# A change to a kernel

A Trainium2 kernel in Tile. Each change is traced through the code before it is run; then its result is given, and at the end why.

## The inputs

From the reference program:

~~~python
D_MODEL = 1024
BATCH = 1
SEQ = 2048
DEPTH = 1
DEC_BATCH = 8
DEC_SEQ = 4
PAST_LEN = 16384
PAGE_SIZE = 128
N_META = 16
S5_WIDTH = D_MODEL // 2
S5_GROUP = 16
S5_GROUPS = S5_WIDTH // S5_GROUP
S5_STATE = 64
GDN_HEADS = 4
GDN_DK = 128
GDN_DV = 128
GDN_KW = GDN_HEADS * GDN_DK
GDN_VW = GDN_HEADS * GDN_DV
QKV_W = 2 * GDN_KW + GDN_VW
CONV_W = 4
CHUNK = 64
D_FF = ((8 * D_MODEL + 3 * 256 - 1) // (3 * 256)) * 256
IN_W = S5_WIDTH + QKV_W + GDN_VW + 2 * GDN_HEADS + 2 * D_MODEL
EPS = 1e-6
kernel_name = "hybrid_s5_gated_deltanet_step"
F32 = jnp.float32
~~~

The reference program's inputs, by name, type and shape:

~~~text
x_prompt: float32 [1, 2048, 1024]
x_sample: float32 [8, 4, 1024]
state_s5_re: float32 [1, 8, 32, 64]
state_s5_im: float32 [1, 8, 32, 64]
state_gdn: float32 [1, 8, 4, 128, 128]
state_conv: float32 [1, 8, 3, 1536]
meta_tokens: float32 [16, 1024]
norm_mix_pre: float32 [1, 1024]
norm_mix_post: float32 [1, 1024]
norm_ffn_pre: float32 [1, 1024]
norm_ffn_post: float32 [1, 1024]
w_in: float32 [1, 1024, 4616]
s5_A_re: float32 [1, 32, 64]
s5_A_im: float32 [1, 32, 64]
s5_B_re: float32 [1, 32, 64, 16]
s5_B_im: float32 [1, 32, 64, 16]
s5_C_re: float32 [1, 32, 16, 64]
s5_C_im: float32 [1, 32, 16, 64]
s5_log_dt: float32 [1, 32]
s5_D: float32 [1, 512]
w_s5_glu_a: float32 [1, 512, 1024]
w_s5_glu_b: float32 [1, 512, 1024]
gdn_conv_w: float32 [1, 4, 1536]
gdn_A_log: float32 [1, 4]
gdn_dt_bias: float32 [1, 4]
gdn_norm: float32 [1, 128]
w_gdn_out: float32 [1, 512, 1024]
w_out: float32 [1, 1024, 1024]
w_ffn_gate: float32 [1, 1024, 2816]
w_ffn_up: float32 [1, 1024, 2816]
w_ffn_down: float32 [1, 2816, 1024]
~~~

## The kernel

This version passes the check below. Parts that the changes do not touch are left out, as marked.

~~~python
import math
from contextlib import ExitStack
import concourse.bass as bass
import concourse.tile as tile
from concourse import mybir
F32 = mybir.dt.float32
F32R = mybir.dt.float32r
I32 = mybir.dt.int32
BF16 = mybir.dt.bfloat16
AF = mybir.ActivationFunctionType
OP = mybir.AluOpType
PSUM = bass.MemoryType.PSUM
P = 128
D = 1024
NM = 16
SEQ = 2048
NB = 4
BLK = SEQ // NB
NSQ = 8
TS = 4
SMP = NSQ * TS
H = 4
FF = 2816
# ... lines 24 to 26 left out
NL = (NM + SEQ) // 8
UW = NL + 16
YW = NL + 8
SPC = 64
QW = SPC + SEQ
# ... lines 32 to 36 left out
PW = 560
CW = 592
def ap_of(t, off, dims):
    return bass.AP(tensor=t.tensor, offset=t.offset + off, ap=[list(d) for d in dims])
class Trunk:
    def __init__(self, ctx, tc, io, upto=99):
        self.ctx, self.tc, self.nc, self.io = ctx, tc, tc.nc, io
# ... lines 44 to 49 left out
    def pool(self, name, bufs, stack=None, **kw):
        return (stack or self.ctx).enter_context(self.tc.tile_pool(name=name, bufs=bufs, **kw))
    def c2(self, name):
        return self.cv.tile([P, CW], F32, tag="c2", bufs=self.nc2, name=name)
    def g2(self, name):
        return self.gd.tile([P, H, P], F32, tag="g2", bufs=8, name=name)
# ... lines 56 to 70 left out
    def exp(self, out, x, tag):
# ... lines 72 to 82 left out
        cs = [1.0 / math.factorial(i) for i in range(8)]
        v.tensor_scalar(n, r, cs[7], None, op0=OP.mult)
        for i in range(6, 0, -1):
            v.scalar_tensor_tensor(n, n, cs[i], r, op0=OP.add, op1=OP.mult)
# ... lines 87 to 93 stand in the diff
        for src, c0, c1, a in parts:
            dst = raw[:, c0:c1]
            if a:
                dst = dst.rearrange("p (a m) -> p a m", a=a)
# ... lines 98 to 106 stand in the diff
        kt = k // P
        return ap_of(w, c0, [[n, P], [P * n, kt], [1, m]])
    def mm3(self, ps, wh, wl, xh, xl, first, last):
        t = self.nc.tensor
        t.matmul(ps, wh, xh, start=first, stop=False)
        t.matmul(ps, wh, xl, start=False, stop=False)
        t.matmul(ps, wl, xh, start=False, stop=last)
    def constants(self):
# ... lines 115 to 123 stand in the diff
        nc.vector.tensor_scalar(self.ident, jp, 0.0, None, op0=OP.is_equal)
        self.triu = c.tile([P, P], F32, name="triu")
# ... lines 126 to 129 left out
        perm = self.small.tile([P, P], F32, tag="permn", bufs=1, name="permn")
        nc.vector.tensor_scalar(self.perm, jp, 64.0, None, op0=OP.is_equal)
        nc.vector.tensor_scalar(perm, jp, -64.0, None, op0=OP.is_equal)
# ... lines 133 to 144 stand in the diff
        nc.sync.dma_start(self.cw, ap_of(self.io["gdn_conv_w"], 0, [[1, P], [1536, 4], [P, 12]]))
        self.alog = c.tile([P, H], F32, name="alog")
        nc.sync.dma_start(self.alog, ap_of(self.io["gdn_A_log"], 0, [[0, P], [1, H]]))
        self.dtb = c.tile([P, H], F32, name="dtb")
        nc.sync.dma_start(self.dtb, ap_of(self.io["gdn_dt_bias"], 0, [[0, P], [1, H]]))
# ... lines 150 to 152 left out
    def load_tokens(self, b, meta):
        nc, io = self.nc, self.io
        xp, xs, mt = io["x_prompt"], io["x_sample"], io["meta_tokens"]
        for i in range(5 if b == 0 else 4):
            t = self.tm.tile([P, D], F32, tag="tm", name="xt")
            if meta and b == 0:
# ... lines 159 to 162 left out
                nc.sync.dma_start(t[n0:n1], ap_of(xp, (P * i - NM + n0) * D, [[D, n1 - n0], [1, D]]))
                if i == 4:
                    nc.sync.dma_start(t[NM:NM + SMP], xs)
                yield t, P if i < 4 else NM + SMP, P * i
            elif i < 4:
                nc.sync.dma_start(t, ap_of(xp, (BLK * b + P * i) * D, [[D, P], [1, D]]))
                yield t, P, P * i
            else:
                nc.sync.dma_start(t[0:SMP], xs)
                yield t, SMP, BLK
    def rstd_of(self, tiles, tag):
# ... lines 174 to 177 left out
        if any(r < P for _, r, _ in tiles):
            nc.vector.memset(ss, 1.0)
        for i, (t, r, _) in enumerate(tiles):
# ... lines 181 to 189 left out
            y = t if inplace else self.tm.tile([P, D], F32, tag="tm", name="xn")
            nc.vector.tensor_scalar(y[:r], t[:r], rs[:r, i:i + 1], None, op0=OP.mult)
            ys.append((y, r, c))
        c0 = tiles[0][2]
# ... lines 194 to 215 left out
    def proj(self, ps, wh, wl, xh, xl, m, c0, c1, kts=8, koff=0, first=True, last=True):
# ... lines 217 to 221 left out
    def p1_setup(self):
        nc, io = self.nc, self.io
        z = self.const.tile([P, 64], F32, name="zero")
        nc.vector.memset(z, 0.0)
        self.zero = z
        for m in range(4):
            for s, c in ((4, NL), (0, NL + 8)):
                nc.sync.dma_start(self.u_d[P * m:P * m + P, s:s + 4, c:c + 8],
                                  z[:, 0:32].rearrange("p (s n) -> p s n", s=4))
        for m in range(12):
            nc.sync.dma_start(ap_of(self.qkv_d, m * P * QW + NM, [[QW, P], [1, 16]]), z[:, 0:16])
        sts = []
        for i in range(2):
            st = self.tm.tile([P, D], F32, tag="tm", name="stc")[:24, :768]
            nc.sync.dma_start(st, io["state_conv"].rearrange("o b j w -> (o b j) w")[:, 768 * i:768 * i + 768])
            sts.append(st)
        self.stT = self.p1c.tile([P, 12, NSQ, 3], F32, name="stT")
        for m in range(12):
            ps = self.pt.tile([P, BLK], F32, tag="pt", name="pst")
            nc.tensor.transpose(ps[:, 0:24], sts[m // 6][:, m % 6 * P:(m % 6 + 1) * P], self.ident[:24, :24])
            nc.scalar.activation(self.stT[:, m].rearrange("p b j -> p (b j)"), ps[:, 0:24], AF.Copy)
        self.carry = [self.p1c.tile([P, 12, 3], F32, name=f"carry{i}") for i in range(2)]
        nc.vector.memset(self.carry[0], 0.0)
        self.cvo = self.p1c.tile([P, 12, 9, 3], F32, name="cvo")
    def colgroups(self, width):
        return [(0, width // 2), (width // 2, width)] if width > BLK else [(0, width)]
    def p1_u(self, b, m, xh, xl, w):
        nc = self.nc
        width = PW if b == 0 else BLK
# ... lines 251 to 253 left out
        for c0, c1 in self.colgroups(width):
            ps = self.pm.tile([P, BLK], F32, tag="pm", name="psu")[:, :c1 - c0]
# ... lines 256 to 267 left out
    def p1_qkv(self, b, m, xh, xl, w_):
        nc = self.nc
        width = PW if b == 0 else BLK
        np_ = NM + BLK if b == 0 else BLK
        raw = self.c2("raw")
# ... lines 273 to 277 left out
        for c0, c1 in self.colgroups(width):
            ps = self.pm.tile([P, BLK], F32, tag="pm", name="psq")[:, :c1 - c0]
# ... lines 280 to 312 left out
    def gdn_setup(self):
        nc, c = self.nc, self.const
        ii = c.tile([SPC, SPC], I32, name="ii")
        ip = c.tile([SPC, 1], I32, name="ip")
        idf = c.tile([SPC, SPC], F32, name="idf")
        idp = c.tile([SPC, 1], F32, name="idp")
        nc.gpsimd.iota(ii, pattern=[[1, SPC]], base=0, channel_multiplier=0)
        nc.gpsimd.iota(ip, pattern=[[0, 1]], base=0, channel_multiplier=1)
        for t, o, by_col in ((ii, idf, True), (ip, idp, False)):
            for a, sh in ((0, 4), (32, 2)):
                sl = (slice(None), slice(a, a + 32)) if by_col else (slice(a, a + 32), slice(None))
                nc.vector.tensor_scalar(t[sl], t[sl], sh, None, op0=OP.logical_shift_right)
            nc.vector.tensor_copy(o, t)
        self.seg = c.tile([SPC, SPC], F32, name="seg")
        nc.vector.tensor_scalar(self.seg, idf, idp[:, 0:1], None, op0=OP.is_equal)
        self.triu_s = c.tile([SPC, SPC], F32, name="triu_s")
        nc.vector.tensor_mul(self.triu_s, self.seg, self.triu[:SPC, :SPC])
        self.mlo_s = c.tile([SPC, SPC], F32, name="mlo_s")
        nc.vector.tensor_mul(self.mlo_s, self.seg, self.mlo[:SPC, :SPC])
        for nm in ("gc", "beta", "egc", "ekd", "egl", "c1", "cv_", "gg"):
            setattr(self, nm, c.tile([P, 17, H], F32, name="k_" + nm))
        self.egls = c.tile([P, NSQ, H], F32, name="egls")
        raw = c.tile([P, 8, 8], F32, name="abr")
        self.abh = c.tile([P, 64], F32R, name="abh")
        self.abl = c.tile([P, 64], F32R, name="abl")
        nc.sync.dma_start(raw, self.wcols(self.w_in, C_AB, 8))
        r = raw.rearrange("p a b -> p (a b)")
        nc.scalar.activation(self.abh, r, AF.Copy)
        nc.vector.tensor_sub(self.abl, r, self.abh.bitcast(F32))
        self.U = [self.gd.tile([P, H, P], F32, name=f"U{i}") for i in range(2)]
        self.T6 = [self.gd.tile([SPC, H, SPC], F32, name=f"T6{i}") for i in range(2)]
        for u in self.U + self.T6:
            nc.gpsimd.memset(u, 0.0)
        self.S = [self.gd.tile([P, H, P], F32, name=f"S{i}") for i in range(2)]
# ... lines 347 to 349 left out
    def p1_ab(self, b, xh, xl):
        nc, v = self.nc, self.nc.vector
        width = PW if b == 0 else BLK
        ab = self.c2("ab")[:8, :PW]
        for c0, c1 in self.colgroups(width):
            ps = self.pm.tile([P, BLK], F32, tag="pm", name="psa")[:8, :c1 - c0]
# ... lines 356 to 373 left out
        sl = slice(i0, i0 + n)
        sh = [P, 5, H]
# ... lines 376 to 385 left out
        cs = [2.0 / (2 * i + 1) for i in range(9)]
        v.tensor_scalar(pl, s2, cs[8], None, op0=OP.mult)
        for i in range(7, 0, -1):
            v.scalar_tensor_tensor(pl, pl, cs[i], s2, op0=OP.add, op1=OP.mult)
        v.scalar_tensor_tensor(pl, pl, cs[0], s, op0=OP.add, op1=OP.mult)
# ... lines 391 to 393 left out
        v.tensor_scalar(self.beta[:, sl], xa, 0.5, 0.5, op0=OP.mult, op1=OP.add)
# ... lines 395 to 401 left out
        if b == 0:
# ... lines 403 to 410 left out
            gs = self.small.tile([SPC, NSQ, H], F32, tag="gs", bufs=1, name="gs")
            v.tensor_tensor(gs, self.seg[:, 32:SPC:4, None].to_broadcast([SPC, NSQ, H]),
                            gg[:SPC, 0:1].to_broadcast([SPC, NSQ, H]), op=OP.mult)
            nc.tensor.matmul(pt[:, 384:416], self.ones[:SPC], gs.rearrange("p a b -> p (a b)"),
                             start=True, stop=True)
            ge = self.small.tile([P, 32], F32, tag="ge", bufs=1, name="ge")
# ... lines 417 to 420 left out
            nc.sync.dma_start(ap_of(self.gct_d, 0, [[P, H], [1, SPC]]), gt)
# ... lines 422 to 425 left out
        nc.sync.dma_start(ap_of(self.gct_d, (i0 + off) * H * P, [[P, m], [1, P]]), gt)
        v.tensor_sub(e, gl, self.gc[:, sl])
# ... lines 428 to 442 stand in the diff
        n = len(ch)
        i0 = ch[0][0]
        ssk = self.small.tile([P, 5, H], F32, tag="ssk", bufs=1, name="ssk")
        v.memset(ssk, 1.0)
        zs = []
# ... lines 448 to 454 stand in the diff
            dj = self.gd.tile([P, P], F32, tag="dj", bufs=1, name="dj")[:nt, :nt]
            for h in range(H):
                v.scalar_tensor_tensor(dj, ps[:, h], 1.0, self.ident[:nt, :nt], op0=OP.mult, op1=OP.mult,
                                       accum_out=ssk[:nt, i, h:h + 1])
            z = self.g2("Z")[:nt, :, :nt]
# ... lines 460 to 468 left out
            for h in range(H):
                v.scalar_tensor_tensor(z[:, h], z[:, h], rb[:nt, h:h + 1], msk, op0=OP.mult, op1=OP.mult)
            nc.sync.dma_start(ap_of(self.m_d, ci * P * H * P, [[H * P, nt], [P, H], [1, nt]]), z)
            yield
    def gdn_beta(self, chunks, v):
        nc = self.nc
        m = self.tm.tile([P, D], F32, tag="tm", name="bm").rearrange("p (a b) -> p a b", a=32)
        t = self.tm.tile([P, D], F32, tag="tm", name="bt").rearrange("p (a b) -> p a b", a=32)
        w = self.gd.tile([P, 256], F32, tag="bw", bufs=1, name="bw")
        np_ = 0
        for ci, nt, _ in chunks:
            for h in range(H):
                k = nt // 32
                nc.sync.dma_start(m[np_:np_ + k], ap_of(self.m_d, ci * P * H * P + h * P,
                                                        [[32 * H * P + 32, k], [H * P, 32], [1, 32]]))
                np_ += k
        yield
        v.tensor_scalar(t[:np_], m[:np_], -1.0, None, op0=OP.mult)
        v.memset(t[:np_].rearrange("p a b -> p (a b)")[:, 0:1024:33], 1.0)
        for j in range(1, 31):
            r = 31 - j
            wv = w[:np_, :r * j].rearrange("p (a b) -> p a b", a=r)
            v.tensor_tensor(wv, m[:np_, j + 1:, j:j + 1].to_broadcast([np_, r, j]),
                            t[:np_, j:j + 1, :j].to_broadcast([np_, r, j]), op=OP.mult)
            v.tensor_tensor(t[:np_, j + 1:, :j], t[:np_, j + 1:, :j], wv, op=OP.subtract)
            if j % 6 == 0:
                yield
        p0 = 0
        for ci, nt, _ in chunks:
            k = H * nt // 32
            if nt == P:
                nc.sync.dma_start(self.t_d[ci].rearrange("h k i j -> (h k) i j"), t[p0:p0 + k])
            else:
                for h in range(H):
# ... lines 503 to 523 stand in the diff
            for h in range(H):
                nc.tensor.matmul(px[a:a + 32, h, 0:32], M[a + 32:a + 64, h, a:a + 32], V[a + 32:a + 64, h],
                                 start=True, stop=True)
            v.tensor_copy(X[a:a + 32], px[a:a + 32, :, 0:32])
        po = self.gp.tile([P, H, P], F32, tag="gp", name="po")
        for h in range(H):
            for a in (0, 64):
                nc.tensor.matmul(po[a:a + 32, h, 0:32], T[a:a + 32, h], X[a:a + 32, h], start=True, stop=True)
            nc.tensor.matmul(po[32:64, h, 0:32], X[0:32, h], T[0:32, h], start=True, stop=True)
        T6 = self.T6[ci % 2]
        for a in (0, 64):
            nc.scalar.activation(U[a:a + 32, :, a + 32:a + 64], po[a:a + 32, :, 0:32], AF.Copy, scale=-1.0)
        nc.scalar.activation(T6[32:64, :, 0:32], po[32:64, :, 0:32], AF.Copy, scale=-1.0)
        for k in range(2):
            nc.gpsimd.tensor_copy(T6[32 * k:32 * k + 32, :, 32 * k:32 * k + 32], T[32 * k:32 * k + 32])
        px = self.gp.tile([P, H, P], F32, tag="gp", name="px")
        X2 = self.gd.tile([SPC, H, SPC], F32, tag="X2", bufs=1, name="X2")
        for h in range(H):
            nc.tensor.matmul(px[0:64, h, 0:64], M[64:128, h, 0:64], U[64:128, h, 64:128], start=True, stop=True)
        v.tensor_copy(X2, px[0:64, :, 0:64])
        po = self.gp.tile([P, H, P], F32, tag="gp", name="po")
        for h in range(H):
            nc.tensor.matmul(po[0:64, h, 0:64], T6[:, h], X2[:, h], start=True, stop=True)
        nc.scalar.activation(U[0:64, :, 64:128], po[0:64, :, 0:64], AF.Copy, scale=-1.0)
# ... lines 548 to 562 stand in the diff
        for h in range(H):
            nc.tensor.transpose(kp[:, h], x[:, 4 + h], self.ident)
        kd = self.g2("kd")[:n]
        v.tensor_tensor(kd, kp, self.bc(self.ekd, ci, n), op=OP.mult)
        vp = self.gp.tile([P, H, P], F32, tag="gp", name="vp")[:n]
        for h in range(H):
            nc.tensor.transpose(vp[:, h], xv[:, h], self.ident)
        vc = self.g2("vc")[:n]
        v.tensor_tensor(vc, vp, self.bc(self.cv_, ci, n), op=OP.mult)
        pq = self.gp.tile([P, H, P], F32, tag="gp", name="pq")[:n, :, :n]
        for h in range(H):
            nc.tensor.matmul(pq[:, h], x[:, 4 + h], x[:, h], start=True, stop=True)
        v.tensor_mul(e, pq, e)
        sq = self.g2("qsq")[:, :, :n]
        nc.scalar.activation(sq, x[:, 0:4], AF.Square)
        return x, U, kd, vc, e, sq
    def q_norm(self, sq, n):
        nc = self.nc
        pn = self.gp.tile([P, H, P], F32, tag="gp", name="pn")[:n, 0, 0:H]
        for h in range(H):
            nc.tensor.matmul(pn[:, h:h + 1], sq[:, h], self.ones[:, 0:1], start=True, stop=True)
        qn = self.small.tile([P, H], F32, tag="qn", bufs=2, name="qn")[:n]
        nc.vector.tensor_copy(qn, pn)
        return qn
    def o_out(self, o, sq, n, lo, hi, col):
# ... lines 588 to 591 left out
        j = self.gd.tile([P, P], F32, tag="oj", bufs=1, name="oj")
        r = slice(lo, hi)
        qn = self.q_norm(sq, n)
# ... lines 595 to 599 left out
        v.tensor_tensor(o[r], o[r], rs[r, :, None].to_broadcast([hi - lo, H, P]), op=OP.mult)
        pT = self.gp.tile([P, H, P], F32, tag="gp", name="pT")
        w = hi - lo
        for h in range(H):
            nc.tensor.transpose(pT[:, h, :w], o[r, h], self.ident[r, r])
        oT = self.g2("oT")
        nc.scalar.activation(oT[:, :, :w], pT[:, :, :w], AF.Copy)
# ... lines 607 to 613 stand in the diff
        for h in range(H):
            nc.tensor.matmul(pk[:, h], x[:, 4 + h], S[:, h], start=True, stop=True)
        r = self.g2("r")
        for h in range(H):
            v.scalar_tensor_tensor(r[:, h], pk[:, h], self.c1[:, ci, h:h + 1], vc[:, h], op0=OP.mult, op1=OP.add)
        pv = self.gp.tile([P, H, P], F32, tag="gp", name="pv")
        for h in range(H):
            nc.tensor.matmul(pv[:, h], U[:, h], r[:, h], start=True, stop=True)
        vt = self.g2("vt")
        nc.scalar.activation(vt, pv, AF.Copy)
        pS = self.gp.tile([P, H, P], F32, tag="gp", name="pS")
        for h in range(H):
            nc.tensor.matmul(pS[:, h], kd[:, h], vt[:, h], start=True, stop=True)
        for h in range(H):
            v.scalar_tensor_tensor(Sn[:, h], S[:, h], self.egl[:, ci, h:h + 1], pS[:, h], op0=OP.mult, op1=OP.add)
        o = self.g2("o")
        pq = self.gp.tile([P, H, P], F32, tag="gp", name="pqs")
        for h in range(H):
            nc.tensor.matmul(pq[:, h], x[:, h], S[:, h], start=True, stop=True)
        v.tensor_tensor(o, pq, self.bc(self.egc, ci, P), op=OP.mult)
        po = self.gp.tile([P, H, P], F32, tag="gp", name="pqv")
        for h in range(H):
            nc.tensor.matmul(po[:, h], qk[:, h], vt[:, h], start=True, stop=True)
        v.tensor_add(o, o, po)
        if ci == 16:
            nc.sync.dma_start(self.io["p_gdn"].rearrange("o b h k v -> k (o b h) v"), Sn)
        yield
# ... lines 641 to 654 stand in the diff
                nc.tensor.matmul(pk[:, h, 8 * q:8 * q + 8], s8[:, q], rhs, start=True, stop=True)
        ks = self.gd.tile([P, H, 2, 32], F32, tag="X2", bufs=1, name="ks")
# ... lines 657 to 659 left out
        pt = self.gp.tile([P, H, P], F32, tag="gp", name="pkt")
        po = self.gp.tile([P, H, P], F32, tag="gp", name="pqt")
# ... lines 662 to 664 left out
        r = self.g2("r")[:SPC]
        v.tensor_copy(r, vc)
        o = self.g2("o")
        for h in range(H):
            v.scalar_tensor_tensor(r[R, h], pt[R, h], self.c1[R, 0, h:h + 1], vc[R, h], op0=OP.mult, op1=OP.add)
        v.tensor_tensor(o[R], po[R], self.egc[R, 0, :, None].to_broadcast([32, H, P]), op=OP.mult)
        pv = self.gp.tile([P, H, P], F32, tag="gp", name="pv")[:SPC]
        for h in range(H):
            nc.tensor.matmul(pv[:, h], U[:SPC, h, :SPC], r[:, h], start=True, stop=True)
        vt = self.g2("vt")[:SPC]
        nc.scalar.activation(vt, pv, AF.Copy)
        pS = self.gp.tile([P, H, P], F32, tag="gp", name="pS")
        for h in range(H):
            nc.tensor.matmul(pS[:, h], kd[0:NM, h], vt[0:NM, h], start=True, stop=True)
        v.tensor_copy(self.S[0], pS)
        po = self.gp.tile([P, H, P], F32, tag="gp", name="pqv")
        for h in range(H):
            nc.tensor.matmul(po[:SPC, h], qk[:, h], vt[:, h], start=True, stop=True)
        v.tensor_add(o[R], o[R], po[R])
        for h in range(H):
# ... lines 685 to 692 stand in the diff
                                 vm[R, q0:q0 + 4].rearrange("p a b -> p (a b)"), start=True, stop=True)
                for q in range(q0, q0 + 4):
                    v.scalar_tensor_tensor(s8[:, q], s8[:, q], self.egls[:, q, h:h + 1], pS[:, q - q0],
                                           op0=OP.mult, op1=OP.add)
            nc.sync.dma_start(io["s_gdn"].rearrange("o b h k v -> (o h) k b v")[h], s8)
            yield
        yield
        self.o_out(o, sq, SPC, 32, SPC, SEQ)
    def s5_setup(self):
        nc, v, gp, io = self.nc, self.nc.vector, self.nc.gpsimd, self.io
        c = self.const
# ... lines 704 to 710 left out
        lr, li, dt, th, ld, mg, ar, ai, nr, t1, t2, t3 = [sm(i) for i in range(12)]
# ... lines 712 to 715 left out
        nc.sync.dma_start(ld, ap_of(io["s5_log_dt"], 0, [[0, P], [1, G]]))
        self.exp(dt, ld, "s5")
        v.tensor_mul(t1, lr, dt)
        self.exp(mg, t1, "s5")
        yield
# ... lines 721 to 737 left out
        lo, hi = slice(0, 64), slice(64, P)
# ... lines 739 to 748 left out
        gp.iota(ni, pattern=[[1, NL]], base=0, channel_multiplier=0)
        v.tensor_copy(nn, ni)
        yield
        for q0 in range(0, G // 2, 3):
            sets = []
            for q in range(q0, min(q0 + 3, G // 2)):
                cs = self.c2("rcs")[:, :2 * NL].rearrange("p (k n) -> p k n", k=2)
# ... lines 756 to 817 left out
        for hf in range(2):
# ... lines 819 to 850 left out
            for g0 in range(h0, h0 + 16, 4):
# ... lines 852 to 875 left out
                K = self.tm.tile([P, D], F32, tag="tm", name="s5k")[:16].rearrange("p (g k) -> p g k", g=4)
# ... lines 877 to 879 left out
                gp.tensor_tensor(dg, self.ident[:16, None, :16].to_broadcast([16, 4, 16]),
                                 ld[:16, gs, None].to_broadcast([16, 4, 16]), op=OP.mult)
# ... lines 882 to 885 left out
                yield
# ... lines 887 to 889 left out
                yield
# ... lines 891 to 895 left out
                Wo = self.tm.tile([P, D], F32, tag="tm", name="s5w").rearrange("p (g k m) -> p g k m", g=4, k=2)
# ... lines 897 to 901 left out
                yield
    def s5_states(self):
        nc, io = self.nc, self.io
        t = self.p1c.tile([P, 864], F32, name="s5h")
        f = lambda i: t[:, 256 * i:256 * i + 256].rearrange("p (b g) -> p b g", b=NSQ)
# ... lines 907 to 910 left out
        for i in range(2):
            r = self.c2("h0r")[:, :256]
            for k, a in enumerate((re, im, im, re)):
                nc.sync.dma_start(r[:, 64 * k:64 * k + 64], a[P * i:P * i + P])
            ps = self.pt.tile([P, BLK], F32, tag="pt", name="pst")
# ... lines 916 to 932 stand in the diff
        nc.tensor.matmul(pw2[:, :NL], wv[:, 1], U[:, :NL], start=True, stop=True)
        ab = self.c2("sab")
        a, b = ab[:, :NL], ab[:, NL:2 * NL]
        v.tensor_mul(a, pw[:, :NL], cs[:, 0])
        v.tensor_mul(b, pw2[:, :NL], cs[:, 1])
        v.tensor_copy(self.whs[:, :, g], pw[:, NL + 8:UW])
        gp.tensor_add(a, a, b)
        v.tensor_tensor_scan(b, self.rr[:, g:g + 1].to_broadcast([P, NL]), a, 0.0, op0=OP.mult, op1=OP.add)
        z = self.c2("z").rearrange("p (k n) -> p k n", k=2)
        gp.memset(z[:, :, 0:1], 0.0)
        v.tensor_mul(z[:, 0, 1:NL], b[:, :NL - 1], cs[:, 0, :NL - 1])
        gp.tensor_mul(z[:, 1, 1:NL], b[:, :NL - 1], cs[:, 1, :NL - 1])
# ... lines 945 to 950 stand in the diff
        nc.tensor.matmul(py[:, :NL], wv[:, 3], z[:, 1, :NL], start=False, stop=True)
        qy = self.c2("gqy")
        q, y = qy[:, :YW], qy[:, YW:2 * YW]
        k0 = math.sqrt(2.0 / math.pi)
        nc.scalar.activation(q, py, AF.Square)
        v.tensor_scalar(q, q, 0.044715 * k0, k0, op0=OP.mult, op1=OP.add)
        v.tensor_mul(q, py, q)
        nc.scalar.activation(q, q, AF.Tanh)
        v.scalar_tensor_tensor(y, q, 1.0, py, op0=OP.add, op1=OP.mult)
        nc.sync.dma_start(ap_of(self.y_d, g * 128 * YW, [[YW, 8], [8 * YW, 16], [1, YW]]), y)
    def s5_finish(self):
        nc, v, io = self.nc, self.nc.vector, self.io
        ps = self.pt.tile([P, BLK], F32, tag="pt", name="pst")
        nc.tensor.matmul(ps[:, 0:32], self.perm, self.glast, start=True, stop=True)
        hf = self.small.tile([P, 2, 32], F32, tag="s5hf", bufs=1, name="hf")
# ... lines 966 to 974 left out
        a4 = lambda t: t[:, None, :].to_broadcast([P, NSQ, 32])
# ... lines 976 to 989 left out
    def p1_gate(self, b, m, xh, xl, w):
        nc = self.nc
        z = m < 4
        width = PW if b == 0 else BLK
        t = self.c2("gt")
        for c0, c1 in self.colgroups(width):
            ps = self.pm.tile([P, BLK], F32, tag="pm", name="psg")[:, :c1 - c0]
# ... lines 997 to 1001 left out
        if b == 0:
            nc.sync.dma_start(ap_of(self.zg_d, r0, [[XW, P], [1, BLK]]), t[:, NM:NM + BLK])
            nc.sync.dma_start(ap_of(self.zg_d, r0 + SEQ, [[XW, P], [1, SMP]]), t[:, NM + BLK:PW])
        else:
            nc.sync.dma_start(ap_of(self.zg_d, r0 + b * BLK, [[XW, P], [1, BLK]]), t[:, :BLK])
    def load_cols(self, dst, src, row, b):
        nc = self.nc
        nc.sync.dma_start(dst[:, 0:BLK], ap_of(src, row * XW + b * BLK, [[XW, P], [1, BLK]]))
        if b == 0:
            nc.sync.dma_start(dst[:, BLK:BLK + SMP], ap_of(src, row * XW + SEQ, [[XW, P], [1, SMP]]))
    def split(self, x, hi, lo, scale):
        self.nc.scalar.activation(hi, x, AF.Copy, scale=scale)
        self.nc.vector.scalar_tensor_tensor(lo, x, scale, hi.bitcast(F32), op0=OP.mult, op1=OP.subtract)
    def pages(self, n):
        new = lambda nm: [self.pg.tile([P, 2, PW], F32R, tag="pg", name=nm) for _ in range(n)]
        return new("pgh"), new("pgl")
    def rows_out(self, hs, ls, acc, tiles, wu, first):
        nc = self.nc
        for (a, r, c0) in acc:
            for half in range(2):
                cs = slice(BLK * half, BLK * half + BLK)
                ps = self.pm.tile([P, BLK], F32, tag="pm", name="psr")[:r]
                n = len(wu)
                for k, (wh, wl) in enumerate(wu):
                    h, l = hs[:, k, c0:c0 + r], ls[:, k, c0:c0 + r]
                    nc.tensor.matmul(ps, h, wh[:, cs], start=k == 0, stop=False)
                    nc.tensor.matmul(ps, h, wl[:, cs], start=False, stop=False)
                    nc.tensor.matmul(ps, l, wh[:, cs], start=False, stop=k == n - 1)
                if first:
# ... lines 1031 to 1040 stand in the diff
            self.load_cols(o, self.on_d, h * P, b)
            self.load_cols(z, self.zg_d, h * P, b)
            v.scalar_tensor_tensor(o[:, :width], o[:, :width], self.g_gdn[:, 0:1], z[:, :width],
                                   op0=OP.mult, op1=OP.mult)
            self.split(o[:, :width], oh[h // 2][:, h % 2, :width], ol[h // 2][:, h % 2, :width], 0.5)
        sh, sl = self.pages(2)
        for m in range(4):
# ... lines 1048 to 1051 left out
            if b == 0:
                nc.sync.dma_start(y[:, BLK:BLK + SMP].rearrange("p (j n) -> p j n", j=4), rows[:, 0:4, NL:YW])
            for c0, c1, j in ((0, BLK, 8), (BLK, BLK + SMP, 4)):
                if c0 >= width:
                    continue
# ... lines 1057 to 1062 stand in the diff
        for part in range(4):
            ga = self.wload([(self.wcols(self.w_ga, part * 256, 256, 512), 0, 1024, 4)])
            gb = self.wload([(self.wcols(self.w_gb, part * 256, 256, 512), 0, 1024, 4)])
            go = self.wload([(self.wcols(self.w_go, part * 256, 256, 512), 0, 1024, 4)])
            mh = self.pg.tile([P, 2, PW], F32R, tag="pg", name="mh")
            ml = self.pg.tile([P, 2, PW], F32R, tag="pg", name="ml")
            for q in range(2):
                m = 2 * part + q
# ... lines 1071 to 1073 left out
                for c0, c1 in cgs:
# ... lines 1075 to 1077 left out
                        ps = self.pm.tile([P, BLK], F32, tag="pm", name=nm)[:, :w]
# ... lines 1079 to 1083 left out
                    psb = prod(gb, sh, sl, "psgb")
                    tg = self.c2("tg")[:, :w]
                    nc.scalar.activation(tg, psb, AF.Tanh, scale=0.5)
                    psa = prod(ga, sh, sl, "psga")
                    v.scalar_tensor_tensor(tg, tg, 1.0, psa, op0=OP.add, op1=OP.mult)
                    v.scalar_tensor_tensor(ta[:, cl], ta[:, cl], 1.0, tg, op0=OP.add, op1=OP.mult)
                    pso = prod(go, oh, ol, "psgo")
# ... lines 1091 to 1099 stand in the diff
                x = self.tm.tile([P, D], F32, tag="tm", name="xr")
                src = io["x_prompt"] if c < BLK else io["x_sample"]
                nc.sync.dma_start(x[:r], ap_of(src, (BLK * b + c) * D if c < BLK else 0, [[D, r], [1, D]]))
                v.scalar_tensor_tensor(a[:r], a[:r], rs[:r, i:i + 1], self.r_post[:r], op0=OP.mult, op1=OP.mult)
# ... lines 1104 to 1114 stand in the diff
                   self.pg.tile([P, 2, PW], F32R, tag="pg", name="hdl")) for _ in fs]
            for q in range(2):
                f0 = (2 * part + q) * P
                wg = self.wload([(self.wcols(self.w_fg, f0, P), 0, 1024, 8)])
                wu = self.wload([(self.wcols(self.w_fu, f0, P), 0, 1024, 8)])
                for (b, fh, fl, _), (hh, hl) in zip(fs, hs):
                    for c0, c1 in self.colgroups(BLK + SMP if b == 0 else BLK):
                        w = c1 - c0
                        psg = self.pm.tile([P, BLK], F32, tag="pm", name="psfg")[:, :w]
                        self.proj(psg, wg[0], wg[1], fh, fl, P, c0, c1)
                        psu = self.pm.tile([P, BLK], F32, tag="pm", name="psfu")[:, :w]
                        self.proj(psu, wu[0], wu[1], fh, fl, P, c0, c1)
                        t = self.c2("ft")[:, :w]
                        nc.scalar.activation(t, psg, AF.Tanh, scale=0.5)
# ... lines 1129 to 1138 stand in the diff
                    x = self.tm.tile([P, D], F32, tag="tm", name="x2")
                    nc.sync.dma_start(x[:r], self.x2_d[self.row(b, c):self.row(b, c) + r])
                    v.scalar_tensor_tensor(a[:r], a[:r], rs[:r, i:i + 1], self.r_fpost[:r], op0=OP.mult, op1=OP.mult)
                    nc.gpsimd.tensor_add(a[:r], a[:r], x[:r])
                    if c < BLK:
                        dst = ap_of(io["y_prompt"], (BLK * b + c) * D, [[D, r], [1, D]])
# ... lines 1145 to 1150 stand in the diff
            co = self.tm.tile([P, D], F32, tag="tm", name="co")[:27, :768]
            for m0 in range(6 * i, 6 * i + 6, 3):
# ... lines 1153 to 1157 left out
            cs = slice(768 * i, 768 * i + 768)
            nc.sync.dma_start(io["p_conv"].rearrange("o b j w -> (o b j) w")[:, cs], co[0:3])
            nc.sync.dma_start(io["s_conv"].rearrange("o b j w -> (o b j) w")[:, cs], co[3:27])
    def run(self):
        nc, io = self.nc, self.io
# ... lines 1163 to 1167 left out
        for nm, shape in (("m_d", (17, P, H, P)), ("t_d", (17, H, 4, 32, 32)), ("on_d", (512, XW)),
                          ("zg_d", (20 * P, XW)), ("tt_d", (G, P, P)), ("wv_d", (G, P, 4, P)),
                          ("cs_d", (G, 64, 2, NL)), ("y_d", (G * 16, 8, YW)), ("x2_d", (XW, D)),
                          ("u_d", (G * 16, 8, UW)), ("qkv_d", (1536, QW)), ("gct_d", (17, H, P))):
            setattr(self, nm, self.scratch(nm, shape))
# ... lines 1173 to 1179 stand in the diff
            self.pgb = self.pool("pgb", 8, ph)
            self.tm = self.pool("tm", 4, ph)
# ... lines 1182 to 1208 stand in the diff
        return t
    def step(self, q, n):
        while q and n > 0:
            try:
                next(q[0])
                n -= 1
            except StopIteration:
                q.pop(0)
    def drain(self, q):
        self.step(q, 1 << 30)
    def deltas(self, b):
        for ci, nt, c0 in self.chunks(b):
            yield from (self.gdn_special() if ci == 0 else self.gdn_chunk(ci, c0))
            yield
    def alphas(self, p):
        ch = []
        for b in (2 * p, 2 * p + 1):
            yield from self.gdn_alpha(b)
            ch += self.chunks(b)
        if p == 0:
            yield from self.gdn_beta(ch[:1], self.nc.gpsimd)
# ... lines 1230 to 1237 stand in the diff
        xs = {}
        for b, pool in ((2 * p, self.pga), (2 * p + 1, self.pgb)):
            w = BLK if b % 2 else PW
            new = lambda nm: [pool.tile([P, 2, w], F32R, tag="pg", name=nm) for _ in range(4)]
            hi, lo = new("hh"), new("hl")
# ... lines 1243 to 1248 stand in the diff
        gates = [("gate", m) for m in range(20)]
        units = (u if p else []) + units + qkv(0, 4) + qkv(8, 12) + gates + ([] if p else u)
        for i, (kind, m) in enumerate(units):
# ... lines 1252 to 1264 left out
            if kind == "u" and m == 3 and p:
                self.drain(self.qb)
                self.qb.append(self.s5_groups())
            if kind == "qkv" and m == 3:
                self.qa.append(self.alphas(p))
# ... lines 1270 to 1273 left out
            self.step(self.qa, 2)
            self.step(self.qb, 2)
INS = ["x_prompt", "x_sample", "state_s5_re", "state_s5_im", "state_gdn", "state_conv", "meta_tokens",
       "norm_mix_pre", "norm_mix_post", "norm_ffn_pre", "norm_ffn_post", "w_in",
# ... lines 1278 to 1285 left out
def trunk(tc, io, upto=99):
# ... lines 1287 to 1293 left out
    io, arrays = {}, {}
# ... lines 1295 to 1297 left out
        io[name] = nc.dram_tensor(name, a.shape, mybir.dt.from_np(a.dtype), kind="ExternalInput").ap()
    for name, shape in OUTS:
        io[name] = nc.dram_tensor(name, shape, F32, kind="ExternalOutput").ap()
# ... lines 1301 to 1304 left out
~~~

## The check

Each version is built for the chip and then run in the instruction-level simulator with its race detector on. The run must end, and the outputs must be finite and agree with the reference within bounds. A version can fail by a data race, a semaphore race, a deadlock, NaN or inf, wrong values, a read of memory that it has not written, or a refusal by the build. The simulator fills memory that was never written with NaN and refuses most reads of bytes that still belong to an earlier tile. Tile gives a tile its slot at its first write; tiles of one tag take their slots in the order in which the code first writes them, while other ready work may be reordered; a deadlock over slots is found when the kernel is built.

## Change 1, to the kernel above

~~~diff
--- before.py
+++ after.py
@@ -87,7 +87,7 @@
         v.scalar_tensor_tensor(out, n, 1.0, e.bitcast(F32), op0=OP.add, op1=OP.mult)
     def wload(self, parts, eng=0):
         nc = self.nc
-        raw = self.wp.tile([P, 1024], F32, tag="wr", bufs=2, name="wr")
+        raw = self.wp.tile([P, 1024], F32, tag="wr", bufs=self.wraw, name="wr")
         hi = self.wp.tile([P, 1024], F32R, tag="wh", bufs=self.wbufs, name="wh")
         lo = self.wp.tile([P, 1024], F32R, tag="wl", bufs=self.wbufs, name="wl")
         n = 0
@@ -98,9 +98,9 @@
             nc.sync.dma_start(dst, src)
             n = max(n, c1)
         nc.scalar.activation(hi[:, :n], raw[:, :n], AF.Copy)
-        self.wsub += 1
-        e = nc.gpsimd if self.wsub % 2 else nc.vector
-        e.tensor_sub(lo[:, :n], raw[:, :n], hi[:, :n].bitcast(F32))
+        c = n * 11 // 32
+        nc.gpsimd.tensor_sub(lo[:, :c], raw[:, :c], hi[:, :c].bitcast(F32))
+        nc.vector.tensor_sub(lo[:, c:n], raw[:, c:n], hi[:, c:n].bitcast(F32))
         return hi, lo
     def wcols(self, w, c0, m, k=D):
         n = w.shape[1]
@@ -115,9 +115,8 @@
         nc = self.nc
         c = self.const = self.pool("const", 1)
         self.small = self.pool("small", 2)
-        self.wp = self.pool("wp", 1)
-        self.wbufs = 3
-        self.wsub = 0
+        self.g_mix = c.tile([P, 8], F32, name="g_mix")
+        nc.sync.dma_start(self.g_mix, ap_of(self.io["norm_mix_pre"], 0, [[1, P], [P, 8]]))
         jp = c.tile([P, P], I32, name="jp")
         nc.gpsimd.iota(jp, pattern=[[1, P]], base=0, channel_multiplier=-1)
         self.ident = c.tile([P, P], F32, name="ident")
@@ -133,12 +132,13 @@
         nc.vector.tensor_sub(self.perm, self.perm, perm)
         self.ones = c.tile([P, P], F32, name="ones")
         nc.vector.memset(self.ones, 1.0)
+    def gains(self):
+        nc, c = self.nc, self.const
         def col(name, n):
             t = c.tile([P, n], F32, name="c_" + name)
             a = self.io[name]
             nc.sync.dma_start(t, ap_of(a, 0, [[1, P], [P, n]]))
             return t
-        self.g_mix = col("norm_mix_pre", 8)
         self.g_ffn = col("norm_ffn_pre", 8)
         self.g_gdn = col("gdn_norm", 1)
         self.cw = c.tile([P, 4, 12], F32, name="cw")
@@ -428,15 +428,16 @@
         self.exp(self.egl[:, sl], gl, "ab")
         self.exp(self.egc[:, sl], self.gc[:, sl], "ab")
         self.exp(self.ekd[:, sl], e, "ab")
-    def decay(self, ci, n, lower):
+    def decay_load(self, ci, n):
+        e = self.g2("E")[:n, :, :n]
+        self.nc.sync.dma_start(e, ap_of(self.gct_d, ci * H * P, [[0, n], [P, H], [1, n]]))
+        return e
+    def decay(self, e, ci, n, lower):
         nc = self.nc
-        e = self.g2("E")[:n, :, :n]
-        nc.sync.dma_start(e, ap_of(self.gct_d, ci * H * P, [[0, n], [P, H], [1, n]]))
         for h in range(H):
             nc.vector.tensor_scalar(e[:, h], e[:, h], self.gc[:n, ci, h:h + 1], 0.0,
                                     op0=OP.subtract, op1=OP.max if lower else OP.min)
         nc.scalar.activation(e, e, AF.Exp, scale=-1.0 if lower else 1.0)
-        return e
     def gdn_alpha(self, b):
         nc, v = self.nc, self.nc.vector
         ch = self.chunks(b)
@@ -448,7 +449,9 @@
         for i, (ci, nt, c0) in enumerate(ch):
             kT = self.g2("kTa")[:, :, :nt]
             nc.sync.dma_start(kT, ap_of(self.qkv_d, 512 * QW + c0, [[QW, P], [P * QW, H], [1, nt]]))
-            e = self.decay(ci, nt, True)
+            e = self.decay_load(ci, nt)
+            yield
+            self.decay(e, ci, nt, True)
             ps = self.gp.tile([P, H, P], F32, tag="gp", name="psk")[:nt, :, :nt]
             for h in range(H):
                 nc.tensor.matmul(ps[:, h], kT[:, h], kT[:, h], start=True, stop=True)
@@ -503,21 +506,32 @@
                     nc.sync.dma_start(self.t_d[ci, h, 0:2], t[p0 + 2 * h:p0 + 2 * h + 2])
             p0 += k
         yield
-    def gdn_gamma(self, ci):
+    def gdn_loads(self, ci, c0):
+        nc = self.nc
+        n = SPC if ci == 0 else P
+        T = self.gd.tile([P, H, 32], F32, tag="T32", bufs=2, name="T32")[:n]
+        nc.sync.dma_start(T, ap_of(self.t_d, ci * H * 4096, [[32, n], [4096, H], [1, 32]]))
+        M = None
+        if ci:
+            M = self.g2("M")
+            nc.sync.dma_start(M, self.m_d[ci])
+        e = self.decay_load(ci, n)
+        x = self.gd.tile([P, 8, P], F32, tag="kq", bufs=2, name="kq")[:, :, :n]
+        xv = self.g2("xv")[:, :, :n]
+        nc.sync.dma_start(x, ap_of(self.qkv_d, c0, [[QW, P], [P * QW, 8], [1, n]]))
+        nc.sync.dma_start(xv, ap_of(self.qkv_d, 1024 * QW + c0, [[QW, P], [P * QW, H], [1, n]]))
+        return T, M, e, x, xv
+    def gdn_gamma(self, ci, T, M):
         nc, v = self.nc, self.nc.vector
         n = SPC if ci == 0 else P
         nb = n // 32
         U = self.U[ci % 2]
-        T = self.gd.tile([P, H, 32], F32, tag="T32", bufs=1, name="T32")[:n]
         V = self.gd.tile([P, H, 32], F32, tag="U32", bufs=1, name="U32")[:n]
-        nc.sync.dma_start(T, ap_of(self.t_d, ci * H * 4096, [[32, n], [4096, H], [1, 32]]))
         v.transpose(V.rearrange("p a b -> p (a b)"), T.rearrange("p a b -> p (a b)"))
         for k in range(nb):
             nc.gpsimd.tensor_copy(U[32 * k:32 * k + 32, :, 32 * k:32 * k + 32], V[32 * k:32 * k + 32])
         if ci == 0:
             return U
-        M = self.g2("M")
-        nc.sync.dma_start(M, self.m_d[ci])
         px = self.gp.tile([P, H, P], F32, tag="gp", name="px")
         X = self.gd.tile([P, H, 32], F32, tag="X", bufs=1, name="X")
         for a in (0, 64):
@@ -548,15 +562,11 @@
         return U
     def bc(self, coef, ci, n):
         return coef[:n, ci, :, None].to_broadcast([n, H, P])
-    def gdn_prep(self, ci, c0):
+    def gdn_prep(self, ci, T, M, e, x, xv):
         nc, v = self.nc, self.nc.vector
         n = SPC if ci == 0 else P
-        x = self.gd.tile([P, 8, P], F32, tag="kq", bufs=2, name="kq")[:, :, :n]
-        xv = self.g2("xv")[:, :, :n]
-        nc.sync.dma_start(x, ap_of(self.qkv_d, c0, [[QW, P], [P * QW, 8], [1, n]]))
-        nc.sync.dma_start(xv, ap_of(self.qkv_d, 1024 * QW + c0, [[QW, P], [P * QW, H], [1, n]]))
-        U = self.gdn_gamma(ci)
-        e = self.decay(ci, n, False)
+        self.decay(e, ci, n, False)
+        U = self.gdn_gamma(ci, T, M)
         msk = (self.triu_s if ci == 0 else self.triu)[:, None, :].to_broadcast([n, H, n])
         nc.gpsimd.tensor_tensor(e, e, msk, op=OP.mult)
         kp = self.gp.tile([P, H, P], F32, tag="gp", name="kp")[:n]
@@ -607,7 +617,9 @@
         nc.sync.dma_start(ap_of(self.on_d, col, [[SEQ + SMP, P], [P * (SEQ + SMP), H], [1, w]]), oT[:, :, :w])
     def gdn_chunk(self, ci, c0):
         nc, v = self.nc, self.nc.vector
-        x, U, kd, vc, qk, sq = self.gdn_prep(ci, c0)
+        ld = self.gdn_loads(ci, c0)
+        yield
+        x, U, kd, vc, qk, sq = self.gdn_prep(ci, *ld)
         yield
         S, Sn = self.S[(ci + 1) % 2], self.S[ci % 2]
         pk = self.gp.tile([P, H, P], F32, tag="gp", name="pk")
@@ -641,14 +653,20 @@
         self.o_out(o, sq, P, 0, P, (ci - 1) * P)
     def gdn_special(self):
         nc, v, io = self.nc, self.nc.vector, self.io
-        x, U, kd, vc, qk, sq = self.gdn_prep(0, 0)
+        ld = self.gdn_loads(0, 0)
+        yield
+        x, U, kd, vc, qk, sq = self.gdn_prep(0, *ld)
         yield
         R = slice(32, SPC)
         pk = self.gp.tile([P, H, P], F32, tag="gp", name="pks")
-        for h in range(H):
-            s = self.tm.tile([P, D], F32, tag="tm", name="Ss")
-            s8 = s.rearrange("p (b d) -> p b d", b=NSQ)
+        def load_S(h):
+            s8 = self.tm.tile([P, D], F32, tag="tm", name="Ss").rearrange("p (b d) -> p b d", b=NSQ)
             nc.sync.dma_start(s8, io["state_gdn"].rearrange("o b h k v -> (o h) k b v")[h])
+            return s8
+        nxt = load_S(0)
+        for h in range(H):
+            s8, nxt = nxt, (load_S(h + 1) if h < H - 1 else None)
+            yield
             for q in range(NSQ):
                 c = 32 + 4 * q
                 rhs = x[:, h:h + 5:4, c:c + 4]
@@ -685,8 +703,7 @@
             vm = self.tm.tile([P, D], F32, tag="tm", name="vm").rearrange("p (q d) -> p q d", q=NSQ)
             v.tensor_tensor(vm[R], vt[R, h:h + 1].to_broadcast([32, NSQ, P]),
                             self.seg[R, 32:SPC:4, None].to_broadcast([32, NSQ, P]), op=OP.mult)
-            s8 = self.tm.tile([P, D], F32, tag="tm", name="Ss").rearrange("p (b d) -> p b d", b=NSQ)
-            nc.sync.dma_start(s8, io["state_gdn"].rearrange("o b h k v -> (o h) k b v")[h])
+            s8 = load_S(h)
             for q0 in (0, 4):
                 pS = self.gp.tile([P, H, P], F32, tag="gp", name="pSs")
                 nc.tensor.matmul(pS.rearrange("p a b -> p (a b)"), kd[R, h],
@@ -916,17 +933,20 @@
             for k in range(2):
                 nc.tensor.transpose(ps[:, P * k:P * k + P], r[:, P * k:P * k + P], self.ident)
                 nc.scalar.activation(t[:, 256 * k + P * i:256 * k + P * i + P], ps[:, P * k:P * k + P], AF.Copy)
-    def s5_group(self, g):
-        nc, v, gp = self.nc, self.nc.vector, self.nc.gpsimd
+    def s5_load(self, g):
+        nc = self.nc
         U = self.c2("U")[:, :UW]
         nc.sync.dma_start(U, ap_of(self.u_d, g * 128 * UW, [[UW, 8], [8 * UW, 16], [1, UW]]))
         wv = self.g2("wv")
         nc.sync.dma_start(wv, self.wv_d[g])
-        T = self.gd.tile([P, P], F32, tag="T", bufs=2, name="T")
+        T = self.gd.tile([P, P], F32, tag="T", bufs=3, name="T")
         nc.sync.dma_start(T, self.tt_d[g])
         cs = self.c2("cs")[:, :2 * NL].rearrange("p (k n) -> p k n", k=2)
         for k in range(2):
             nc.sync.dma_start(cs[64 * k:64 * k + 64], self.cs_d[g])
+        return U, wv, T, cs
+    def s5_state(self, g, U, wv, T, cs):
+        nc, v, gp = self.nc, self.nc.vector, self.nc.gpsimd
         pw = self.gp.tile([P, BLK], F32, tag="gp", name="pw")
         nc.tensor.matmul(pw[:, :UW], wv[:, 0], U, start=True, stop=True)
         pw2 = self.gp.tile([P, BLK], F32, tag="gp", name="pw2")
@@ -945,6 +965,9 @@
         gp.tensor_copy(z[:, 0, NL:YW], self.h0[:, :, g])
         gp.tensor_copy(self.glast[:, g:g + 1], b[:, NL - 1:NL])
         gp.tensor_copy(self.clast[:, :, g:g + 1], cs[:, :, NL - 1:NL])
+        return z
+    def s5_out(self, g, U, wv, T, z):
+        nc, v = self.nc, self.nc.vector
         py = self.gp.tile([P, BLK], F32, tag="gp", name="py")[:, :YW]
         nc.tensor.matmul(py, T, U[:, :YW], start=True, stop=False)
         nc.tensor.matmul(py, wv[:, 2], z[:, 0, :YW], start=False, stop=False)
@@ -1031,10 +1054,9 @@
                     nc.scalar.activation(a[:r, cs], ps, AF.Copy)
                 else:
                     nc.vector.tensor_add(a[:r, cs], a[:r, cs], ps)
-    def p2_mix(self, b):
-        nc, v, io = self.nc, self.nc.vector, self.io
+    def p2_prep(self, b):
+        nc, v = self.nc, self.nc.vector
         width = BLK + SMP if b == 0 else BLK
-        cgs = self.colgroups(width)
         oh, ol = self.pages(2)
         for h in range(H):
             o, z = self.c2("on"), self.c2("zz")
@@ -1057,6 +1079,12 @@
                 vw = lambda t: t.rearrange("p (n j) -> p n j", j=j)
                 self.split(y[:, c0:c1].rearrange("p (j n) -> p n j", j=j),
                            vw(sh[m // 2][:, m % 2, c0:c1]), vw(sl[m // 2][:, m % 2, c0:c1]), 0.5)
+        return oh, ol, sh, sl
+    def p2_mix(self, b, prep, tail, nxt):
+        nc, v, io = self.nc, self.nc.vector, self.io
+        oh, ol, sh, sl = prep
+        width = BLK + SMP if b == 0 else BLK
+        cgs = self.colgroups(width)
         acc = [(self.tm.tile([P, D], F32, tag="tm", name="acc"), P, P * i) for i in range(4)]
         if b == 0:
             acc.append((self.tm.tile([P, D], F32, tag="tm", name="acc"), SMP, BLK))
@@ -1091,9 +1119,14 @@
                     v.scalar_tensor_tensor(tb[:, cl], tb[:, cl], 1.0, pso, op0=OP.add, op1=OP.mult)
                     v.scalar_tensor_tensor(tb[:, cl], tb[:, cl], 2.0, ta[:, cl], op0=OP.mult, op1=OP.add)
                     self.split(tb[:, cl], mh[:, q, cl], ml[:, q, cl], 0.25)
+            self.drain(tail)
+            if part == 2 and nxt is not None:
+                prep = self.p2_prep(nxt)
             wu = [self.wload([(ap_of(self.w_o, (2 * part + q) * P * D, [[D, P], [1, D]]), 0, D, 0)]) for q in range(2)]
             self.rows_out(mh, ml, acc, None, wu, part == 0)
-        fh, fl = self.pages(4)
+        return acc, prep
+    def p2_tail(self, b, acc, fh, fl):
+        nc, v, io = self.nc, self.nc.vector, self.io
         for grp in self.pairs(acc):
             rs = self.rstd_of(grp, "m")
             for i, (a, r, c) in enumerate(grp):
@@ -1104,11 +1137,12 @@
                 nc.gpsimd.tensor_add(a[:r], a[:r], x[:r])
                 nc.sync.dma_start(self.x2_d[self.row(b, c):self.row(b, c) + r], a[:r])
             self.to_features(grp, self.g_ffn, fh, fl, False)
-        return fh, fl, [(r, c) for _, r, c in acc]
+            yield
     def row(self, b, c):
         return BLK * b + c if c < BLK else SEQ
-    def p2_ffn(self, fs):
+    def p2_ffn(self, fs, tail, nxt):
         nc, v, io = self.nc, self.nc.vector, self.io
+        prep = None
         accs = [[(self.tm.tile([P, D], F32, tag="tm", name="facc"), r, c) for r, c in tl] for _, _, _, tl in fs]
         for part in range(FF // 256):
             hs = [(self.pg.tile([P, 2, PW], F32R, tag="pg", name="hdh"),
@@ -1129,10 +1163,16 @@
                         v.scalar_tensor_tensor(t, t, 1.0, psg, op0=OP.add, op1=OP.mult)
                         v.tensor_mul(t, t, psu)
                         self.split(t, hh[:, q, c0:c1], hl[:, q, c0:c1], 0.5)
+                    self.drain(tail)
+            if part == FF // 256 - 1 and nxt is not None:
+                prep = self.p2_prep(nxt)
             wd = [self.wload([(ap_of(self.w_fd, (2 * part + q) * P * D, [[D, P], [1, D]]), 0, D, 0)]) for q in range(2)]
             for (hh, hl), acc in zip(hs, accs):
                 self.rows_out(hh, hl, acc, None, wd, part == 0)
-        for (b, _, _, _), acc in zip(fs, accs):
+        return prep, self.p2_end([f[0] for f in fs], accs)
+    def p2_end(self, bs, accs):
+        nc, v, io = self.nc, self.nc.vector, self.io
+        for b, acc in zip(bs, accs):
             for grp in self.pairs(acc):
                 rs = self.rstd_of(grp, "f")
                 for i, (a, r, c) in enumerate(grp):
@@ -1145,6 +1185,7 @@
                     else:
                         dst = ap_of(io["y_sample"], 0, [[D, r], [1, D]])
                     nc.sync.dma_start(dst, a[:r])
+                yield
     def conv_out(self):
         nc, io = self.nc, self.io
         for i in range(2):
@@ -1173,7 +1214,8 @@
         self.pt = self.pool("pt", 1, space=PSUM)
         self.constants()
         with ExitStack() as ph:
-            self.nc2 = 9
+            self.nc2, self.wbufs, self.wraw = 11, 2, 2
+            self.wp = self.pool("wp", 1, ph)
             self.gd = self.pool("gd", 1, ph)
             self.p1c = self.pool("p1c", 1, ph)
             self.pga = self.pool("pga", 8, ph)
@@ -1182,27 +1224,33 @@
             self.cv = self.pool("cv", 2, ph)
             self.pm = self.pool("pm", 4, ph, space=PSUM)
             self.gp = self.pool("gp", 3, ph, space=PSUM)
-            self.p1_setup()
-            self.gdn_setup()
             self.qa, self.qb = [], [self.s5_setup()]
             for p in range(2):
                 self.p1(p)
             self.drain(self.qb)
             self.drain(self.qa)
         with ExitStack() as ph:
-            self.nc2 = 7
+            self.nc2, self.wbufs, self.wraw = 7, 3, 2
             kw = dict(reuse_waits="tile")
+            self.wp = self.pool("wp2", 1, ph, **kw)
             rows = self.pool("rows", 1, ph, **kw)
             self.tm = self.pool("tm2", 10, ph, **kw)
             self.cv = self.pool("cv2", 2, ph, **kw)
             self.pg = self.pool("pg", 20, ph, **kw)
             self.pm = self.pool("pm2", 7, ph, space=PSUM, **kw)
             self.r_post, self.r_fpost = [self.row_gain(rows, n) for n in ("norm_mix_post", "norm_ffn_post")]
+            prep, tail = self.p2_prep(0), []
             for p in range(2):
                 fs = []
                 for b in (2 * p, 2 * p + 1):
-                    fs.append((b, *self.p2_mix(b)))
-                self.p2_ffn(fs)
+                    acc, prep = self.p2_mix(b, prep, tail, b + 1 if b % 2 == 0 else None)
+                    self.drain(tail)
+                    fh, fl = self.pages(4)
+                    fs.append((b, fh, fl, [(r, c) for _, r, c in acc]))
+                    tail.append(self.p2_tail(b, acc, fh, fl))
+                prep, end = self.p2_ffn(fs, tail, 2 if p == 0 else None)
+                tail.append(end)
+            self.drain(tail)
     def row_gain(self, pool, name):
         t = pool.tile([P, D], F32, name="r_" + name)
         self.nc.sync.dma_start(t, ap_of(self.io[name], 0, [[0, P], [1, D]]))
@@ -1230,8 +1278,16 @@
         yield from self.gdn_beta([c for c in ch if c[0]], self.nc.vector)
     def s5_groups(self):
         self.s5_states()
-        for g in range(32):
-            self.s5_group(g)
+        ld, late = self.s5_load(0), None
+        yield
+        for g in range(33):
+            cur = ld
+            if g < 31:
+                ld = self.s5_load(g + 1)
+            z = self.s5_state(g, *cur) if g < 32 else None
+            if late:
+                self.s5_out(*late)
+            late = (g, *cur[:3], z)
             yield
         self.s5_finish()
     def p1(self, p):
@@ -1243,6 +1299,10 @@
             for grp in self.pairs(self.load_tokens(b, True)):
                 self.to_features(grp, self.g_mix, hi, lo, True)
             xs[b] = hi, lo
+            if b == 0:
+                self.gains()
+                self.p1_setup()
+                self.gdn_setup()
         u = [("u", m) for m in range(4)]
         qkv = lambda a, e: [("qkv", m) for m in range(a, e)]
         units = qkv(4, 8) + [("ab", 0)]
~~~

### Trace

1. Hunks in order.
 - `wload`: `wr` takes `self.wraw`; the low part splits at `c = n*11//32` between Pool and Vector.
 - `constants`/`gains`: `g_mix` first, other gains later; `wp` becomes a phase pool.
 - `decay_load`, `gdn_loads`: loads move ahead of a yield; `T32` has 2 slots; tag `g2` affected.
 - `gdn_special`: `load_S` prefetch on tag `tm`, a yield per head, PSUM tile `pks` spans yields.
 - `s5_group` splits in three; `T` has 3 slots, `c2` has 11.
 - `p2_prep`, `p2_mix`, `p2_tail`, `p2_ffn`, `p2_end`: tags `pg`, `tm`, deferred tails.
 - `run`, `s5_groups`, `p1`: the new driving order.

2. `wload`, n = 1024: c = 352. Pool writes `lo[:, 0:352]`, Vector writes `lo[:, 352:1024]`. The ranges are disjoint and together cover `:n`. Both read `raw` and `hi` in SBUF, which Pool may access. The tile dependencies make a matmul on `lo` follow the writer, or both writers, of the columns it reads. Shared-port contention costs only time. This closes.

3. Slots for weights. In phase 2, `ga`, `gb`, `go` are live together: 3 slots, and `wbufs = 3` there. Their last matmuls precede the two `wu` loads. The FFN holds `wg`, `wu`, then `wd` twice. In phase 1 there are 2. Does a p1 unit need more than two pairs at once? `p1_u`, `p1_qkv` and `p1_gate` take one `w` each; the driver's lines that load `w` are left out. A load further ahead would only wait for an earlier unit's matmuls, which do not depend on that later load.

4. Space. Phase 1 weights go from 8 tiles of 4096 B to 6, minus 8192 B. `c2` adds 2*592*4 = 4736 B, `T32` 512 B, `T` 512 B. The net is 2432 B less. Phase 2 has `wr` 2, `wh` 3, `wl` 3 as before, in `wp2`. PSUM stays at 1+4+3 and 1+7 banks.

5. Does anything read a constant before it exists? The b = 0 `to_features` takes `g_mix`, loaded at the start of `constants`, and transposes need `ident`, also there. `gains()`, `p1_setup()` and `gdn_setup()` run after b = 0's features and before the unit list, so `cw`, `alog`, `zero`, `U` and `S` exist before units. `p1_setup`'s zero DMAs to `u_d` and `qkv_d` still precede the unit writes. `s5_setup` is a generator and first runs at `self.step(self.qb, 2)`. Old lines 150 to 152 and the body of `rstd_of` are left out; whether they are connected is not visible.

6. `gdn_loads`. The writers of `gct_d` (`p1_ab`), `m_d` (`gdn_alpha`) and `t_d` (`gdn_beta`) are traced ahead of the deltas if those are queued behind `alphas` in `qa`; that line is left out. `x` and `xv` are still loaded at a chunk's start, as the old `gdn_prep` did. `decay(e, ...)` now precedes `gdn_gamma`; they share no tile except by reading constants. `gdn_alpha` calls `decay` after the yield and before `z` consumes `e`.

7. Tag `g2`, 8 slots. A chunk after loads holds M, E, xv = 3. After prep it holds E, kd, vc, sq = 4. Adding r gives 5, and vt replaces vc. S5 holds wv(g) and wv(g+1) across a yield = 2, and 3 inside an iteration. The peaks are 5+2 = 7 and 4+3 = 7. In `gdn_special`, after vc is read: E, kd, sq, o and r, then vt in r's place = 5; even with S5's 2 this is 7. It fits.

8. S5 pipeline. Start: load 0, yield. g=0: cur = 0, load 1, state 0, no late. g=1: load 2, state 1, out 0. g=30 loads 31. g=31 loads nothing, state 31, out 30. g=32: z None, out 31. All 32 groups are written before `s5_finish`. `late = (g, *cur[:3], z)` matches `s5_out(g, U, wv, T, z)`.
 - `T`: groups g-1, g, g+1 are three tiles in 3 slots.
 - `c2`: U and z of g-1, U and cs of g, U and cs of g+1 = 6; `sab` 7; z(g) 8; `gqy` comes after sab and cs(g) are done, so 7. The limit is 11; across a yield 4 remain, leaving 7 for unit tiles.
 - PSUM `gp`: pw and pw2, then py: all three banks at most, and the readers of pw are inside the state step.
 - z: column 0 by memset, 1 to NL-1 by multiplies, NL to YW-1 by `h0` for k = 0. `py` reads `z[:, 0, :YW]` and `z[:, 1, :NL]`, both fully written.

9. `load_S`. h=0: s8(0) and s8(1) occupy two of four `tm` slots across the yield; h=3 has no next. The matmuls that read s8 need `x`, s8 and `pk`. Could an S5 setup tile in between wait for a `tm` slot whose release needs `pk`, while `pk` stands behind S5's PSUM tiles? The visible S5 setup shows K and Wo, so 2+2 = 4 slots suffice. Its remaining lines are left out, so no cycle can be shown. Token loading transposes are outside the printed lines. The later loop uses vm and s8 as before. `pks` plus `pkt` and `pqt` is 3 banks.

10. Tag `pg`, 20 slots.
 - mix(0): prep 8, mh/ml 2, at part 2 prep(1) 8 = 18; part 3 adds 2 = 20 while part 2's pair awaits release.
 - mix(1): prep(1) 8, part 0 pair 2, then the drained tail writes fs0 8 = 18; part 1 makes 20.
 - ffn: prep(1) is spent; fs0 8, hs 2, the tail writes fs1 8, hs 2 = 20. The next part's hs follow the `rows_out` that frees the old ones.
 - Last ffn part: prep(2) wants 8 with 20 held. All projections reading fs0 and fs1 precede it in the code and need nothing from it, so 16 slots free; 4+8 = 12.

11. Is fs1 read before its tail writes it? `self.drain(tail)` stands inside the `zip` loop, after the columns of fs[0]. fs[0] was written in mix(1) part 0; fs[1]'s projections come in the next iteration. The same pattern holds for blocks 2 and 3. This closes the sharpest new read.

12. Tag `tm`, 10 slots. mix(1)'s acc is first written in `rows_out`, after the tail: 5 old acc, xr, two xn = 8. `facc` 5+4 = 9 is first written after tail(1) is drained. `p2_end` holds 9 plus x2 = 10, and mix(2)'s acc is written only after that drain. The last `drain(tail)` finishes p = 1. x2_d rows are written in tails and read in `p2_end`, always later in the code, with the same `row(b, c)`.

13. Weighing. No printed line gives a fault. The riskiest new access is the FFN read of fs[1]'s pages, closed by `self.drain(tail)` after fs[0]; next are the exact fits in `pg` and `tm`. What remains is a possible slot cycle around `load_S` or a constant in unprinted lines. The forecast is that the version passes.

Verdict before the run: it passes the check (chance of passing: 80 in 100).

### Result

The version passed the check.

## Why change 1 passed

A near version deadlocked:

~~~text
DeadlockException: Deadlock detected!
Tile acc_22234 (needed by I-22461, InstActivation from kernel.py::1054) is waiting for a slot of tag 'tm' of pool 'tm2' (bufs=10); all of that tag's slots are held by acc_22231, acc_22232, acc_22233, facc_16198, facc_16199, facc_16200, facc_16201, facc_16202, facc_16203, facc_16204.
Tile wh_23273 (needed by I-23276, InstActivation from kernel.py::100) is waiting for a slot of tag 'wh' (without tag= or offset=, a tile's tag is its name) of pool 'wp2' (bufs=3); all of that tag's slots are held by wh_23176, wh_23183, wh_23266.
[cut]
~~~

From that version to this one:

~~~diff
--- before.py
+++ after.py
@@ -1120,10 +1120,9 @@
                     v.scalar_tensor_tensor(tb[:, cl], tb[:, cl], 2.0, ta[:, cl], op0=OP.mult, op1=OP.add)
                     self.split(tb[:, cl], mh[:, q, cl], ml[:, q, cl], 0.25)
-            self.step(tail, 1)
+            self.drain(tail)
             if part == 2 and nxt is not None:
                 prep = self.p2_prep(nxt)
             wu = [self.wload([(ap_of(self.w_o, (2 * part + q) * P * D, [[D, P], [1, D]]), 0, D, 0)]) for q in range(2)]
             self.rows_out(mh, ml, acc, None, wu, part == 0)
-            self.step(tail, 1)
         return acc, prep
     def p2_tail(self, b, acc, fh, fl):
~~~

The tightest place is tag `tm` of pool `tm2`, with 10 slots, at the start of `p2_mix` for block 2. The tail then holds `p2_end`, whose 5 + 4 = 9 `facc` tiles are freed only as its generator advances. `rows_out` next writes four new `acc` tiles, which cannot fit beside nine. `self.drain(tail)` stands before `rows_out`, so all `facc` users and their `x2` tiles are traced before the first `acc` write.

The near version had `self.step(tail, 1)` there. One step at part 0 finishes one pair, leaving 7 `facc` tiles. Three `acc` tiles fill the 10 slots, and the fourth has none. The message lists exactly `acc_22231` to `acc_22233` and `facc_16198` to `facc_16204`, with `acc_22234` waiting for its write by InstActivation, the first-part copy in `rows_out`. The remaining `facc` tiles are freed by later `p2_end` steps, whose `x2` tiles take the same tag behind `acc_22234`, so nothing can free a slot. The `wh_23273` wait is likely a consequence of that stall.

The rule, that tiles of one tag are first written in code order and slots are checked at build, comes from the stated check and the message. Tag `pg` also fits exactly, at 20 of 20. The fs[1] pages are written by the drain inside the FFN's `zip` loop before they are read.

On a chip. No chip run of this version is shown, and a pass in the simulator leaves that open.

The trace in hindsight. The forecast was right. Step 12 decided it: `p2_end` holds 9 plus `x2` = 10, and block 2's `acc` is written only after the drain. That is the wait the near version fell into. The slot counts of steps 7, 8 and 10 and the net 2432 B of step 4 recount correctly. Steps 3, 5, 6 and 9 rested partly on left-out lines: the driver's loading of `w`, the code around `rstd_of`, the queueing of the deltas and the rest of `s5_setup`. The pass settles for the simulator the doubts about a slot cycle around `load_S` and about constants in unprinted lines.

To carry over. When epilogue work is deferred into a generator, count the tiles of its tag still held at the first write of the next block's tiles, and check that enough of the generator is traced before that write.
